# A change to a kernel

A Trainium2 kernel in raw Bass. Each change is traced through the code before it is run; then its result is given, and at the end why.

## The inputs

From the reference program:

~~~python
D_MODEL = 2048
BATCH = 1
SEQ = 512
DEPTH = 1
CHUNK = 64
D_RWKV = D_MODEL // 2
D_HGRN = D_MODEL - D_RWKV
RWKV_HEAD = 64
RWKV_HEADS = D_RWKV // RWKV_HEAD
DECAY_RANK = max(32, int(round(1.8 * D_RWKV ** 0.5 / 32)) * 32)
A_RANK = max(32, int(round(1.8 * D_RWKV ** 0.5 / 32)) * 32)
VRES_RANK = max(32, int(round(1.3 * D_RWKV ** 0.5 / 32)) * 32)
HGRN_EXPAND = 128
HGRN_HEADS = D_HGRN // HGRN_EXPAND
HGRN_HEAD_V = D_HGRN // HGRN_HEADS
RWKV_COLS = 4 * D_RWKV + DECAY_RANK + A_RANK
HGRN_COLS = 4 * D_HGRN
IN_COLS = RWKV_COLS + HGRN_COLS
ALPHA = (2 * DEPTH) ** 0.25
BETA = (8 * DEPTH) ** -0.25
LN_EPS = 1e-5
GN_EPS = 64e-5
RMS_EPS = 1e-5
LB_FLOOR = 1e-30
DEPTH_2 = 2
Q_BLOCK = 128
N_MIXERS = 2
EPS = 1e-6
A_HEADS = 16
A_NOPE = 128
A_ROPE = 64
A_QK = A_NOPE + A_ROPE
A_V = 128
A_Q_LORA = 512
A_KV_LORA = 512
A_WIDTH = A_HEADS * A_V
A_IN = A_Q_LORA + A_KV_LORA + A_ROPE + A_WIDTH
ROPE_THETA = 10000.0
B_HEADS = 8
B_HD = 128
B_V = 2 * B_HD
def setup_inputs(seed=0):
    out = dict(first_inputs(seed))
    for name, value in second_inputs(seed + 1).items():
        if name != "x":
            out[name + "_2"] = value
    return out
def setup_inputs(seed=0):
    import zlib
    import numpy as np
    out = dict(_drawn_inputs(seed))
    spreads = {}
    factors = {'w_decay_up': 8.0,
     'a0': 5.928,
     'k_k': 8.0,
     'k_a': 5.586,
     'ln_x_w': 5.898,
     'ln_x_b': 8.0,
     'g_norm_w': 4.612,
     'a_norm_2': 8.0,
     'a_q_norm_2': 8.0,
     'a_kv_norm_2': 8.0,
     'a_q_gain_2': 8.0,
     'a_k_gain_2': 8.0,
     'b_norm_2': 3.537,
     'b_q_gain_2': 6.818,
     'b_k_gain_2': 6.805,
     'b_lambda_q2_2': 11.087,
     'b_subln_2': 62.168,
     'b_lambda_k1_2': 4.473}
    for name, (base, spread) in spreads.items():
        noise = np.random.default_rng([zlib.crc32(name.encode()), seed]).standard_normal(out[name].shape)
        drawn = base * np.exp(spread * noise) if base else spread * noise
        out[name] = __import__('jax').numpy.asarray(drawn.astype(out[name].dtype))
    for name, factor in factors.items():
        out[name] = (out[name] * factor).astype(out[name].dtype)
    return out
~~~

## The kernel

This version passes the check below. Parts that the changes do not touch are left out, as marked.

~~~python
from contextlib import ExitStack
import numpy as np
import concourse.bass as bass
from concourse import mybir
ACT = mybir.ActivationFunctionType
ALU = mybir.AluOpType
AX = mybir.AxisListType
F32 = mybir.dt.float32
F32R = mybir.dt.float32r
I32 = mybir.dt.int32
P = 128
SEQ = 512
D_MODEL = 2048
KB = D_MODEL // P
TB = SEQ // P
D_RWKV = D_HGRN = D_MODEL // 2
CHUNK = 64
NC_R = SEQ // CHUNK
PAIRS = D_RWKV // P
# ... lines 20 to 64 left out
LEVELS = (2, 4, 8, 16, 32)
H_LEVELS = (64, 32, 16, 8, 4, 2, 1)
# ... lines 67 to 104 left out
CH_EYE, CH_LEVEL = 0, 2 * P
CH_RESET = CH_LEVEL + P * len(H_LEVELS)
CH_END = CH_RESET + SEQ
class Steps:
    def __init__(self, sem, names):
        self.sem, self.order, self.at = sem, names.split(), 0
        self.n = len(self.order)
        assert len(set(self.order)) == self.n
    def done(self, name, turn=0):
        return turn * self.n + (self.order.index(name) + 2)
    def mark(self, name):
        assert self.order[self.at % self.n] == name, (self.order[self.at % self.n], name)
        self.at += 1
        return self.sem
# ... lines 119 to 122 left out
    def after(self, turns=1):
        return turns * self.n + 1
T_LORA = 0
T_RWKV = T_LORA + 1
T_HGRN = T_RWKV + 4 * PAIRS
# ... lines 128 to 138 left out
    def take(self, name, cols, dtype=F32):
        t = self.nc.alloc_sbuf_tensor_at(name, [P, cols], dtype, offset=self.at)
        self.at += -(-4 * cols // 32) * 32
        assert self.at <= self.end, (name, self.at - self.end)
        return t
    def over(self, name, other_start, cols, dtype=F32):
        return self.nc.alloc_sbuf_tensor_at(name, [P, cols], dtype, offset=other_start)
def tokens(ap, width):
    return ap.rearrange("p (c t) -> p c t", t=width)
# ... lines 148 to 154 left out
def build(nc, io):
    stack = ExitStack()
    with stack:
        sem = lambda name: stack.enter_context(nc.semaphore(name))
        steps_of = {"pe": [], "act": [], "dve": []}
        def steps(name, names):
            steps_of[name.split("_")[-1]].append(sem(name))
            return Steps(steps_of[name.split("_")[-1]][-1], names)
# ... lines 163 to 165 left out
        proj = [stack.enter_context(nc.psum_tensor(f"proj{b}", [P, 512], F32)) for b in range(4)]
        work = [stack.enter_context(nc.psum_tensor(f"work{b}", [P, 512], F32)) for b in range(4)]
# ... lines 168 to 206 left out
        tile_free = sem("tile_free")
# ... lines 208 to 234 left out
        def split_weights(pool):
            def split(s, unit, turn, pieces=PIECES):
# ... lines 237 to 242 left out
                for q in range(pieces):
                    pool.wait_ge(hi_done, PIECES * unit + q + 1)
                    pool.tensor_tensor(part(lo_v, s, q), part(raw_v, s, q), part(hi_v, s, q).bitcast(F32),
                                       ALU.subtract).then_inc(w_split, 1)
# ... lines 247 to 346 left out
        def start_act(act):
            for n in range(KB):
                act.wait_ge(S1_PE.sem, S1_PE.done(f"x{n}"))
                act.activation(x_blocks(0, n), tokens(work[n % 4][:, :], P), ACT.Copy).then_inc(S1_ACT.mark(f"hi{n}"), 1)
            act.wait_ge(S1_PE.sem, S1_PE.done("par1"))
            act.activation(par1[:, 0:N1], work[0][:, 0:N1], ACT.Copy).then_inc(S1_ACT.mark("par1"), 1)
            act.wait_ge(S1_PE.sem, S1_PE.done("par2"))
            act.activation(par2[:, 0:N2], work[1][:, 0:N2], ACT.Copy).then_inc(S1_ACT.mark("par2"), 1)
            act.wait_ge(S1_ACT.sem, S1_ACT.done("par1"))
            act.activation(half1[:, 0:N1], par1[:, 0:N1], ACT.Copy, scale=0.5).then_inc(S1_ACT.mark("half1"), 1)
            act.wait_ge(S1_DVE.sem, S1_DVE.done("lb_d"))
            act.activation(lbt[:, 16:24], lbt[:, 8:16], ACT.Exp).then_inc(S1_ACT.mark("e_lb"), 1)
            act.wait_ge(S1_DVE.sem, S1_DVE.done("lb_rest"))
            act.activation(lbt[:, 56:64], lbt[:, 40:48], ACT.Ln, scale=2.0 ** 60).then_inc(S1_ACT.mark("l_floor"), 1)
            act.activation(lbs[:, 8:16], lbt[:, 48:56], ACT.Ln).then_inc(S1_ACT.mark("l_rest"), 1)
            stage_end(act, 1, [(S1_ACT.sem, S1_ACT.after())])
        def start_dve(dve):
            for n in range(KB):
                dve.wait_ge(S1_ACT.sem, S1_ACT.done(f"hi{n}"))
                dve.tensor_tensor(x_blocks(1, n), tokens(work[n % 4][:, :], P), x_blocks(0, n).bitcast(F32),
                                  ALU.subtract).then_inc(S1_DVE.mark(f"lo{n}"), 1)
# ... lines 368 to 372 left out
            dve.tensor_tensor(lbt[:, 8:16], logits, lbt[:, 0:8], ALU.subtract).then_inc(S1_DVE.mark("lb_d"), 1)
# ... lines 374 to 378 left out
            dve.tensor_tensor(lbt[:, 0:8], lbt[:, 32:40], lbt[:, 32:40], ALU.subtract).then_inc(S1_DVE.mark("lb"), 1)
# ... lines 380 to 387 left out
            dve.tensor_tensor(lbs[:, 16:24], lbs[:, 8:16], lbs[:, 0:8], ALU.subtract).then_inc(S1_DVE.mark("l_diff"), 1)
            stage_end(dve, 1, [(S1_DVE.sem, S1_DVE.after())])
        RSQRT = "half_bits guess rx rh rw rv ry sx sh out_"
        def rsqrt_steps(dve, steps, turn, scratch, y, w, out, tag=""):
            n = out.shape[1]
            x, h = (scratch[:, k * n:(k + 1) * n] for k in range(2))
            done = lambda ins, name: ins.then_inc(steps.mark(tag + name), 1)
# ... lines 395 to 426 left out
            run(rsqrt_steps(*args))
        def tagged(tag):
            return " ".join(tag + s for s in RSQRT.split())
        lv = lambda text: " ".join(text.format(m) for m in LEVELS)
        ch = lambda text, n=NC_R: " ".join(text.format(c) for c in range(n))
        PR_PE = steps("prep_pe", "lin ss bonus inv")
        PR_ACT = steps("prep_act", "lora ta tw sq einc eneg eexc")
# ... lines 434 to 442 stand in the diff
        lora_tanh = sem("lora_tanh")
        a2 = Arena(nc, stage2_start, nc.sbuf_usable_end)
        Y0 = 516
        y = a2.take("y", 4 * Y0)
        sh = tokens(a2.take("shifted", 4 * SEQ)[:, :], SEQ)
        ar = a2.take("ar", 2 * SEQ)[:, :].rearrange("p (c x t) -> p c x t", c=NC_R, x=2)
        b_s = a2.take("b_scaled", SEQ)
        k_s = a2.take("k_scaled", SEQ)
        nb = a2.take("tri_b", 2 * SEQ)[:, :].rearrange("p (c x t) -> p c x t", c=NC_R, x=2)
        nk = a2.take("tri_k", 2 * SEQ)[:, :].rearrange("p (c x t) -> p c x t", c=NC_R, x=2)
# ... lines 453 to 455 left out
        a_gate, log_w, k_mod, bonus, log_l, e_exc, e_inc, e_neg, kk, gate, diff, sq_k = (
            a2.take(f"rw_{n}", SEQ)[:, :] for n in ("a_gate", "log_w", "k_mod", "bonus", "log_l", "e_exc", "e_inc",
                                                    "e_neg", "kk", "gate", "diff", "sq_k"))
        wa = a2.take("wa", SEQ)
        lora_s = a2.take("lora_s", P)
        st = a2.take("state", 2 * 64)
        st_d = a2.take("state_decayed", 64)
        as_s = a2.take("as_s", 64)
        u_s = a2.take("u_s", 64)
# ... lines 465 to 472 stand in the diff
        R_, K_, V_, Z_ = range(4)
        mask_ar = c_rwkv[:, CR_AR:CR_AR + P].rearrange("p (x t) -> p x t", x=2)
        c32 = lambda c: slice(c * 32, (c + 1) * 32)
        pair_cols = lambda b: slice(b * P, (b + 1) * P)
        c64 = lambda c: slice(c * 64, (c + 1) * 64)
        def rwkv_project(pe, p, tiles):
            for j in tiles:
                yield from project(pe, U_RWKV + 8 * p + 2 * j, T_RWKV + 4 * p + j, j, U_RWKV + 2 * j)
        def rwkv_pe(pe):
            run(rwkv_project(pe, 0, (R_, K_)))
# ... lines 483 to 502 left out
            stage_end(pe, 2, [(RW_PE.sem, RW_PE.after(PAIRS))])
        def rwkv_prep_pe(pe, p):
# ... lines 505 to 517 left out
            pe.matmul(work[2][:, :], head_ones, rk, start=True, stop=True).then_inc(PR_PE.mark("bonus"), 1)
# ... lines 519 to 522 left out
            mm.then_inc(PR_PE.mark("inv"), 1)
        def rwkv_within_pe(pe, p):
            need = lambda steps, name: pe.wait_ge(steps.sem, steps.done(name, p))
            hold = lambda: pe.sem_inc(pe_waited, 1)
            yield 8
            for name, left, banks in (("AB", b_s, (3, 1)), ("AK", k_s, (0, 2))):
                for half in range(2):
# ... lines 530 to 538 left out
                    mm.then_inc(RW_PE.mark(f"{name}{half}"), 1)
            for name, src, bank, free in (("Bs", b_s, 0, "mK0"), ("Vs", sh[:, V_], 3, "mB0"), ("Ks", k_s, 1, "mB1")):
# ... lines 541 to 543 left out
                mm.then_inc(RW_PE.mark(name), 1)
            yield 4
            need(RW_ACT, "Bs")
            for m in LEVELS:
                need(RW_DVE, f"T{m // 2}")
                hold()
                for c in range(NC_R):
                    for hs in HEADS:
                        mm = pe.matmul(work[0][hs, c64(c)], nb[hs, c, 0], tri[hs, c64(c)], start=True, stop=True)
                mm.then_inc(RW_PE.mark(f"Y{m}"), 1)
                yield 2
                need(RW_DVE, f"Y{m}")
                hold()
                for c in range(NC_R):
                    for hs in HEADS:
                        _, odd = halves(tri_t[hs, c64(c)], m)
                        mm = pe.matmul(work[2][hs, c32(c)], y_m[hs, c64(c)], odd, start=True, stop=True)
                mm.then_inc(RW_PE.mark(f"X{m}"), 1)
                yield 2
        def rwkv_chunks_pe(pe, p, prep, before_state=2):
# ... lines 564 to 570 stand in the diff
                for hs in HEADS:
                    mm = pe.matmul(work[3][hs, c64(NC_R - 1)], nk[hs, c, 0], v_t[hs, c64(c)], start=True, stop=(c == 0))
                if c:
                    need(RW_DVE, f"S{c - 1}")
                    for hs in HEADS:
                        mm = pe.matmul(work[3][hs, c64(NC_R - 1)], ar[hs, c, 0], st[hs, old], start=False, stop=True)
                mm.then_inc(RW_PE.mark(f"AS{c}"), 1)
# ... lines 578 to 588 stand in the diff
                if c < NC_R - 1:
                    for hs in HEADS:
                        pe.matmul(work[0][hs, 128:192], b_t[hs, c64(c)], u_s[hs, :], start=True, stop=False)
                        mm = pe.matmul(work[0][hs, 128:192], k_t[hs, c64(c)], v_t[hs, c64(c)], start=False, stop=True)
                    mm.then_inc(RW_PE.mark(f"S{c}"), 1)
                for hs in HEADS:
                    if c:
                        pe.matmul(work[3][hs, c64(c)], ar[hs, c, 1], st[hs, old], start=True, stop=False)
                    pe.matmul(work[3][hs, c64(c)], nb[hs, c, 1], u_s[hs, :], start=(c == 0), stop=False)
                    mm = pe.matmul(work[3][hs, c64(c)], nk[hs, c, 1], v_t[hs, c64(c)], start=False, stop=True)
                mm.then_inc(RW_PE.mark(f"O{c}"), 1)
# ... lines 600 to 603 left out
            mm.then_inc(RW_PE.mark("back"), 1)
        def rwkv_act(act):
            act.wait_ge(LORA_DVE.sem, LORA_DVE.done("zero_y"))
            tile_done(act, U_LORA + 1)
            act.activation(yt(0), proj[3][:, :], ACT.Copy).then_inc(tile_free, 1)
            act.wait_ge(LORA_DVE.sem, LORA_DVE.done("s"))
            act.activation(wa[0:RANK, :], wa[0:RANK, :], ACT.Tanh).then_inc(lora_tanh, 1)
            def take_tiles(p, tiles):
                for j in tiles:
                    tile_done(act, U_RWKV + 8 * p + 2 * j + 1)
                    act.activation(yt(j), proj[j][:, :], ACT.Copy).then_inc(tile_free, 1)
            take_tiles(0, (R_, K_))
            act.wait_ge(lora_tanh, 1)
            run(rwkv_prep_act(act, 0))
# ... lines 618 to 628 stand in the diff
            need = lambda steps, name: act.wait_ge(steps.sem, steps.done(name, p))
            act.activation(lora_s[:, :], lora[:, bass.ds(p * P, P)], ACT.Copy).then_inc(PR_ACT.mark("lora"), 1)
            need(PR_PE, "lin")
            act.activation(a_gate, work[1][:, :], ACT.Tanh, bias=h1("a0", p), scale=0.5).then_inc(PR_ACT.mark("ta"), 1)
            act.activation(log_w, work[2][:, :], ACT.Tanh, bias=h1("w0", p), scale=0.5).then_inc(PR_ACT.mark("tw"), 1)
            yield
            need(PR_DVE, "kx")
# ... lines 636 to 638 left out
            act.activation(e_inc, log_l, ACT.Exp).then_inc(PR_ACT.mark("einc"), 1)
            act.activation(e_neg, log_l, ACT.Exp, scale=-1.0).then_inc(PR_ACT.mark("eneg"), 1)
            yield
            need(PR_DVE, "Lx")
            act.activation(e_exc, e_exc, ACT.Exp).then_inc(PR_ACT.mark("eexc"), 1)
        def turn_heads(act, dst, bank):
            for q in range(2):
                for h in range(2):
                    ins = act.activation(dst.rearrange("p (b q d) -> p b q d", q=2, d=64)[HEADS[h], :, q],
                                         work[bank][:, :].rearrange("p (b h d) -> p b h d", h=2, d=64)[HEADS[q], :, h],
                                         ACT.Copy)
            return ins
        def rwkv_within_act(act, p):
            need = lambda steps, name: act.wait_ge(steps.sem, steps.done(name, p))
            for name, dst, bank in (("Bs", b_t[:, :], 0), ("Vs", v_t[:, :], 3), ("Ks", k_t[:, :], 1)):
                need(RW_PE, name)
# ... lines 655 to 663 stand in the diff
                need(RW_DVE, f"S{c - 1}")
                old = slice((c % 2) * 64, (c % 2) * 64 + 64)
                act.activation(st_d[:, :], st[:, old], ACT.Copy, scale=ends[:, c:c + 1])\
                   .then_inc(RW_ACT.mark(f"Sd{c}"), 1)
            run(prep)
            yield
            need(RW_DVE, "gcen")
            act.activation(g_sq, g_cen, ACT.Square).then_inc(RW_ACT.mark("gsq"), 1)
            need(RW_PE, "back")
            turn_heads(act, g_out, 0).then_inc(RW_ACT.mark("back"), 1)
# ... lines 674 to 676 left out
        def rwkv_dve(dve):
            for j in range(4):
                ins = dve.memset(y[:, j * Y0:j * Y0 + 1], 0.0)
            ins.then_inc(LORA_DVE.mark("zero_y"), 1)
            dve.wait_ge(tile_free, T_LORA + 1)
            dve.wait_ge(LORA_DVE.sem, LORA_DVE.done("zero_y"))
            dve.tensor_tensor(diff, y_prev(0), yt(0), ALU.subtract).then_inc(LORA_DVE.mark("d"), 1)
# ... lines 684 to 693 left out
            stage_end(dve, 2, [(RW_DVE.sem, RW_DVE.after(PAIRS))])
        def shift(dve, p, j, steps, name):
            dve.wait_ge(tile_free, T_RWKV + 4 * p + j + 1)
            dve.wait_ge(steps.sem, steps.so_far(p))
            dve.tensor_tensor(diff, y_prev(j), yt(j), ALU.subtract).then_inc(steps.mark("d_" + name), 1)
# ... lines 699 to 702 left out
        def rwkv_prep_dve(dve, p):
            need = lambda steps, name: dve.wait_ge(steps.sem, steps.done(name, p))
            chain = lambda: dve.wait_ge(PR_DVE.sem, PR_DVE.so_far(p))
            done = lambda ins, name: ins.then_inc(PR_DVE.mark(name), 1)
# ... lines 707 to 758 left out
            done(dve.tensor_copy(ends, tokens(e_inc, 64)[:, :, 63]), "ends")
            done(dve.scalar_tensor_tensor(ar[:, :, 0, :], tokens(kk, 64), -1.0, tokens(e_exc, 64),
                                          ALU.mult, ALU.mult), "A")
            done(dve.tensor_tensor(ar[:, :, 1, :], tokens(sh[:, R_], 64), tokens(e_inc, 64), ALU.mult), "R")
            yield
            yield from shift(dve, p, V_, PR_DVE, "v")
        def rwkv_within_dve(dve, p):
            need = lambda steps, name: dve.wait_ge(steps.sem, steps.done(name, p))
            chain = lambda: dve.wait_ge(RW_DVE.sem, RW_DVE.so_far(p))
            done = lambda ins, name: ins.then_inc(RW_DVE.mark(name), 1)
# ... lines 769 to 788 left out
            for n, m in enumerate(LEVELS):
# ... lines 790 to 794 left out
                if n == 0:
                    need(RW_ACT, "tz")
                    done(dve.scalar_tensor_tensor(gate, gate, 1.0, sh[:, Z_], ALU.add, ALU.mult), "zz")
                need(RW_PE, f"X{m}")
                _, odd = halves(tri_t, m)
                chain()
                done(dve.tensor_tensor(odd, odd, work[2][:, 0:SEQ // 2].rearrange("p (x m) -> p x m", m=m),
                                       ALU.add), f"X{m}")
                if m < LEVELS[-1]:
                    chain()
                    done(dve.transpose(tri, tri_t), f"T{m}")
        def rwkv_chunks_dve(dve, p, prep):
# ... lines 807 to 812 stand in the diff
                chain()
                done(dve.tensor_copy(as_s[:, :], work[3][:, c64(NC_R - 1)]), f"AS{c}")
                run(prep, PREP_DVE_OPS[c][0])
                need(RW_PE, f"U{c}")
                if c:
                    need(RW_PE, f"O{c - 1}")
                done(dve.tensor_copy(u_s[:, :], work[0][:, 64:128]), f"U{c}")
                run(prep, PREP_DVE_OPS[c][1])
                if c == NC_R - 1:
                    break
                need(RW_PE, f"S{c}")
# ... lines 824 to 888 left out
        def out_split_act(act, st_, blocks):
            for k in blocks:
                act.activation(st_.o_hi[k], st_.source[:, k], ACT.Copy).then_inc(st_.hi.mark(f"hi{k}"), 1)
        def out_split_dve(dve, st_, blocks):
            for k in blocks:
                dve.wait_ge(st_.hi.sem, st_.hi.done(f"hi{k}"))
                dve.tensor_tensor(st_.o_lo[k], st_.source[:, k], st_.o_hi[k].bitcast(F32),
                                  ALU.subtract).then_inc(st_.lo.mark(f"lo{k}"), 1)
        FIRST, LAST = range(UNIT_KB), range(UNIT_KB, KB)
        def flat(ap):
            return ap.rearrange("p a t -> p (a t)")
        o_hi4 = tokens(nc.alloc_sbuf_tensor_at("o_hi4", [P, KB * SEQ], F32R, offset=stage_start)[:, :], SEQ)
        o_lo4 = tokens(nc.alloc_sbuf_tensor_at("o_lo4", [P, KB * SEQ], F32R, offset=o_start)[:, :], SEQ)
        OUT1 = OutStage("out1", 4, U_OUT1, T_OUT1, mix_v, *([v[:, b] for b in range(KB)] for v in (o_hi4, o_lo4)))
# ... lines 903 to 910 stand in the diff
            hg_steps.append(f"Q{m} K{m}")
            hg_steps.append("att" if n == 0 else "m{0} a{0}".format(H_LEVELS[n - 1]))
        hg_steps.append("m1 a1 S1 S2 S3 ms " + RSQRT + " o1 out")
        HG_DVE = steps("hg_dve", " ".join(hg_steps))
        hgrn_consts = sem("hgrn_consts")
        a3 = Arena(nc, stage_start + 4 * UNIT_KB * SEQ, nc.sbuf_usable_end)
        c_hgrn = a3.take("c_hgrn", CH_END)
        hy = a3.take("hy", 4 * SEQ)
        hyt = tokens(hy[:, :], SEQ)
        sig = a3.take("sig", 2 * SEQ)
# ... lines 921 to 930 left out
        HQ, HZ, HF, HI = range(4)
        def in_pairs(v):
            return v.rearrange("p (g q t) -> p g q t", q=2, t=P)
        def straight_and_back(v):
            v = in_pairs(v)
            return v[:, :, 0], v[:, :, 1, ::-1]
# ... lines 937 to 957 left out
        def hgrn_mix_pe(pe, h, before=12):
            need = lambda steps, name: pe.wait_ge(steps.sem, steps.done(name, h))
            yield 2
            pe.wait_ge(HG_DVE.sem, HG_DVE.after(h))
            pe.wait_ge(tile_free, T_HGRN + 4 * h + HI + 1)
# ... lines 963 to 1009 left out
            mm.then_inc(HG_PE.mark("inv"), 1)
        def hgrn_act(act):
            act.preload_act_table_set("natural_log_exp_and_others")
            act.dma_start(c_hgrn[:, :], io["c_hgrn"]).then_inc(hgrn_consts, 16)
            def take_tiles(h):
                for j in range(4):
                    tile_done(act, U_HGRN + 8 * h + 2 * j + 1)
                    if j == HI:
                        for q, out in enumerate(straight_and_back(hyt[:, j])):
                            ins = act.activation(out, in_pairs(proj[j][:, :])[:, :, q], ACT.Copy)
                    else:
                        ins = act.activation(hyt[:, j], proj[j][:, :], ACT.Copy)
                    ins.then_inc(tile_free, 1)
            take_tiles(0)
            with act.Fori(1, H_HEADS) as i:
                hgrn_mix_act(act, i - 1)
                take_tiles(i)
            hgrn_mix_act(act, H_HEADS - 1)
            OUT1.hi.marked_in_loop(UNIT_KB)
            stage_end(act, 3, [(HG_ACT.sem, HG_ACT.after(H_HEADS))])
        def hgrn_mix_act(act, h):
            need = lambda steps, name: act.wait_ge(steps.sem, steps.done(name, h))
            chain = lambda: act.wait_ge(HG_ACT.sem, HG_ACT.so_far(h))
            step = lambda name, out, in_, func, **kw: act.activation(out, in_, func, **kw)\
# ... lines 1034 to 1062 stand in the diff
            step("ekd", t[7], t[7], ACT.Exp)
            for n, m in enumerate(H_LEVELS):
                need(HG_DVE, f"D{m}")
                d_even, d_odd = halves(de[n % 2][:, :], m)
                e_even, e_odd = halves(work[n % 2][:, :], m)
                act.activation(e_odd, d_odd, ACT.Exp)
                step(f"E{m}", e_even, d_even, ACT.Exp, scale=-1.0)
                if n == 0:
                    need(HG_PE, "kd")
                    step("kd", kd_t[:, :], work[2][:, :], ACT.Copy)
# ... lines 1073 to 1075 left out
            step("osq", t[8], t[7], ACT.Square)
        def hgrn_dve(dve):
            dve.wait_ge(hgrn_consts, 16)
            with dve.Fori(0, H_HEADS) as h:
                hgrn_mix_dve(dve, h)
            OUT1.lo.marked_in_loop(UNIT_KB)
            stage_end(dve, 3, [(HG_DVE.sem, HG_DVE.after(H_HEADS))])
        def hgrn_mix_dve(dve, h):
            need = lambda steps, name: dve.wait_ge(steps.sem, steps.done(name, h))
            chain = lambda: dve.wait_ge(HG_DVE.sem, HG_DVE.so_far(h))
# ... lines 1086 to 1120 stand in the diff
                chain()
                done(dve.tensor_tensor(tokens(de[n % 2][:, :], 2 * m), b,
                                       b[:, :, m - 1:m].to_broadcast([P, SEQ // (2 * m), 2 * m]), ALU.subtract), f"D{m}")
            def add_level(n):
                m = H_LEVELS[n]
                need(HG_PE, f"L{m}")
                chain()
                done(dve.tensor_tensor(tokens(masked[:, :], P), tokens(work[2 + n % 2][:, 0:SEQ // 2], P),
                                       repeat(c_hgrn[:, CH_LEVEL + P * n:CH_LEVEL + P * (n + 1)], TB // 2), ALU.mult),
# ... lines 1130 to 1134 left out
            for n, m in enumerate(H_LEVELS):
# ... lines 1136 to 1144 left out
                for q, e in enumerate(straight_and_back(work[n % 2][:, :])):
                    ins = dve.tensor_tensor(blocks(tokens(ke[n % 2][:, :], P), m, q), blocks(in_pairs(t[2])[:, :, q], m, q),
# ... lines 1147 to 1240 left out
        def out1_dve(dve):
# ... lines 1242 to 1246 left out
            def add_tile(i, j):
# ... lines 1248 to 1260 left out
                dve.tensor_tensor(d4[:, :], res[:, c], work[1][:, :], ALU.subtract).then_inc(d_made, 1)
# ... lines 1262 to 1310 left out
        MLA_BANK = lambda j: (j + 1) % 4
# ... lines 1312 to 1360 left out
        def lat_act(act):
            pos = io["positions_2"]
            act.dma_start(pos_i[:, :], pos.to_broadcast([P, SEQ])).then_inc(pos_loaded, 16)
            act.dma_start(pos_col_i[:, :], pos.rearrange("a (b t) -> t (a b)", t=P), allow_slow_non_contiguous=True)\
               .then_inc(pos_loaded, 16)
            for k in range(KB):
                act.wait_ge(LN_DVE.sem, LN_DVE.done(f"n{k}"))
                act.activation(mix_v[:, k], mix_v[:, k], ACT.Identity, bias=p2("ln_b", k)).then_inc(LN_ACT.mark(f"h{k}"), 1)
                act.wait_ge(LN_ACT.sem, LN_ACT.done(f"h{k}"))
                act.activation(xh[k], mix_v[:, k], ACT.Copy, scale=p2("a_norm", k)).then_inc(LN_ACT.mark(f"hi{k}"), 1)
# ... lines 1371 to 1375 left out
            act.activation(r_all[:, :], work[1][:, :], ACT.Copy).then_inc(LN_ACT.mark("rinv"), 1)
            def gate_tanhs(i):
                for j in range(4):
                    act.wait_ge(tile_free, T_GATE + 4 * i + j + 1)
                    act.activation(g_tanh[j % 2][:, :], g_raw[j % 2][:, :], ACT.Tanh, scale=0.5).then_inc(gate_tanh, 1)
            gate_tanhs(0)
            act.wait_ge(POS.sem, POS.done("clip"))
# ... lines 1383 to 1391 left out
            act.activation(ss_rope[:, :], work[0][:, 0:TB], ACT.Copy).then_inc(POS_ACT.mark("ssp"), 1)
# ... lines 1393 to 1404 left out
        def latent_high(act, blocks):
            for k in blocks:
                act.wait_ge(LN2_DVE.sem, LN2_DVE.done(f"n{k}"))
                act.activation(lat_hi[:, k], normed(k), ACT.Copy).then_inc(LN2_ACT.mark(f"hi{k}"), 1)
        def lat_dve(dve):
            chain = lambda: dve.wait_ge(LN_DVE.sem, LN_DVE.so_far())
            done = lambda ins, name: ins.then_inc(LN_DVE.mark(name), 1)
# ... lines 1412 to 1415 left out
            done(dve.tensor_tensor(n_small[:, 16:20], md, md, ALU.mult), "mm")
# ... lines 1417 to 1455 left out
            done = lambda ins, name: ins.then_inc(POS.mark(name), 1)
# ... lines 1457 to 1543 left out
        def latent_norm(dve, x, name):
            chain = lambda: dve.wait_ge(LN2_DVE.sem, LN2_DVE.so_far())
            done = lambda ins, step: ins.then_inc(LN2_DVE.mark(step), 1)
# ... lines 1547 to 1683 left out
        def mla_scale_pe(pe, p, part):
# ... lines 1685 to 1711 left out
            for h in range(2):
                token_values(pe, work[2 + h], m_small[:, 8 + 4 * h:12 + 4 * h]).then_inc(MA_PE.mark(f"inv{h}"), 1)
            v_by_tokens(1)
        def mla_heads_pe(pe, p, first=6, two=(1, 2)):
            need = lambda steps, name: pe.wait_ge(steps.sem, steps.done(name, p))
            yield first
            for k in pipe:
# ... lines 1719 to 1735 left out
                if 1 <= k <= HB:
# ... lines 1737 to 1742 left out
                    mm.then_inc(MA_PE.mark(f"T{k - 1}"), 1)
# ... lines 1744 to 1761 left out
        def mla_heads_act(act, p, split=lambda blocks: None):
# ... lines 1763 to 1768 left out
            act.activation(m_e[0][:, :], work[2][:, :], ACT.Copy).then_inc(MA_ACT.mark("rows"), 1)
            split(range(3, 4))
            def take_values(h):
                act.wait_ge(tile_free, T_MLA + 7 * p + 5 + h)
                tile_done(act, U_MLA + 4 * p + UNIT_OF[5 + h])
                act.activation(m_vr[h][:, :], proj[MLA_BANK(5 + h)][:, :], ACT.Copy).then_inc(tile_free, 1)
            take_values(0)
            high = lambda out, x, name: act.activation(out, x, ACT.Copy).then_inc(MA_ACT.mark(name), 1)
# ... lines 1777 to 1781 left out
            for h in range(2):
                need(MA_PE, f"vt{h}")
                act.activation(m_vt[h][:, :], work[h][:, :], ACT.Copy).then_inc(MA_ACT.mark(f"vt{h}"), 1)
# ... lines 1785 to 1791 left out
            for k in pipe:
                if k < HB:
                    need(MA_DVE, f"nb{k}")
                    act.activation(m_e[k % 2][:, :], m_sc[k % 2][:, :], ACT.Exp, bias=m_row[:, 2 + k % 2:3 + k % 2],
                                   scale=m_small[:, k:k + 1], accum_out=m_row[:, 4 + k % 2:5 + k % 2])\
# ... lines 1797 to 1805 left out
        def mla_dve(dve):
            take_q_and_k(dve, 0, range(4))
            for h in range(2):
                dve.memset(kr_lo[h][HEADS[1 - h], :].bitcast(F32), 0.0).then_inc(kr_zeroed, 1)
# ... lines 1810 to 1813 left out
        def take_tile(dve, p, j):
# ... lines 1815 to 1821 left out
            if j == 2:
                dve.wait_ge(MA_ACT.sem, MA_ACT.done("sq2", p))
                ins = dve.tensor_scalar(dst, proj[MLA_BANK(j)][:, :], p2("q_rope"), None, ALU.mult)
            else:
                ins = dve.tensor_copy(dst, proj[MLA_BANK(j)][:, :])
            ins.then_inc(tile_free, 1)
# ... lines 1828 to 1830 left out
        def mla_heads_dve(dve, p, take_next, split=lambda blocks: None):
            need = lambda steps, name: dve.wait_ge(steps.sem, steps.done(name, p))
            chain = lambda: dve.wait_ge(MA_DVE.sem, MA_DVE.so_far(p))
            done = lambda ins, name: ins.then_inc(MA_DVE.mark(name), 1)
# ... lines 1835 to 1950 left out
        def norm_b_high(act, blocks):
            for k in blocks:
                act.activation(xh[k], mix_v[:, k], ACT.Copy, scale=p2("b_norm", k)).then_inc(NB_ACT.mark(f"hi{k}"), 1)
        def norm_b_low(dve, blocks):
            for k in blocks:
                dve.wait_ge(NB_ACT.sem, NB_ACT.done(f"hi{k}"))
                dve.scalar_tensor_tensor(xl[k], mix_v[:, k], p2("b_norm", k), xh[k].bitcast(F32),
                                         ALU.mult, ALU.subtract).then_inc(NB_DVE.mark(f"lo{k}"), 1)
# ... lines 1959 to 2035 left out
        def diff_pe(pe):
# ... lines 2037 to 2047 left out
            pe.wait_ge(DP_DVE.sem, DP_DVE.done("l2"))
# ... lines 2049 to 2065 left out
        def diff_scale_pe(pe, p, part):
# ... lines 2067 to 2083 left out
            for c in range(2):
                token_values(pe, work[2 + c], d_small[:, 8 + 4 * c:12 + 4 * c]).then_inc(DI_PE.mark(f"inv{c}"), 1)
            run(part)
        def diff_heads_pe(pe, p):
            need = lambda steps, name: pe.wait_ge(steps.sem, steps.done(name, p))
            for k in dpipe:
# ... lines 2090 to 2100 left out
                if 1 <= k <= TB:
# ... lines 2102 to 2107 left out
                    mm.then_inc(DI_PE.mark(f"T{k - 1}"), 1)
# ... lines 2109 to 2128 left out
        def diff_act(act):
            pos = io["positions_2"]
            act.dma_start(d_pos_i[:, :], pos.to_broadcast([P, SEQ])).then_inc(dpos_loaded, 16)
# ... lines 2132 to 2134 left out
            act.activation(d_r[:, :], work[1][:, :], ACT.Copy).then_inc(NB_ACT.mark("rinv"), 1)
            act.wait_ge(DP_DVE.sem, DP_DVE.done("colcf"))
            for b in range(TB):
                act.activation(dist[:, b], d_pos[:, :], ACT.Abs, bias=d_col[:, b:b + 1]).then_inc(DP_ACT.mark(f"d{b}"), 1)
            act.wait_ge(DP_PE.sem, DP_PE.done("lam"))
            act.activation(lam[:, 2:4], work[2][:, 0:2], ACT.Exp).then_inc(DP_ACT.mark("lexp"), 1)
# ... lines 2141 to 2148 left out
        def diff_heads_act(act, p, before_scores=lambda: None):
# ... lines 2150 to 2155 left out
            act.activation(d_vt[:, 0:SEQ], work[2][:, :], ACT.Copy).then_inc(DI_ACT.mark("rows"), 1)
# ... lines 2157 to 2160 left out
            for c in range(2):
                act.activation(dq_hi[c][:, :], d_q[c][:, :], ACT.Copy).then_inc(DI_ACT.mark(f"hq{c}"), 1)
            def gate_tanh_of(x):
                act.wait_ge(tile_free, T_DIFF + 8 * p + 7 + x)
                act.activation(d_gt[:, :], d_gr[:, :], ACT.Tanh, scale=0.5).then_inc(DI_ACT.mark(f"t{x}"), 1)
            gate_tanh_of(0)
            for c in range(2):
                need(DI_DVE, f"k{c}")
                act.activation(dk_hi[c][:, :], d_k[c][:, :], ACT.Copy).then_inc(DI_ACT.mark(f"hk{c}"), 1)
            before_scores()
            gate_tanh_of(1)
            for k in dpipe:
                if k < TB:
                    for c, x in enumerate("ab"):
# ... lines 2175 to 2177 left out
                        act.activation(d_e[c][:, :], d_sc[c][:, :], ACT.Exp, bias=d_row[:, 2 + c:3 + c],
                                       scale=d_small[:, 4 * c + k:4 * c + k + 1], accum_out=d_row[:, 4 + c:5 + c])\
                           .then_inc(DI_ACT.mark(f"e{x}{k}"), 1)
                if 1 <= k <= TB:
# ... lines 2182 to 2184 left out
                    act.activation(d_pt[:, :], work[2][:, :], ACT.Copy).then_inc(DI_ACT.mark(f"pT{k - 1}"), 1)
                if k >= 2:
                    need(DI_PE, f"V{k - 2}")
                    act.activation(tokens(d_v[:, :], SEQ)[:, :, (k - 2) * P:(k - 1) * P], tokens(work[3][:, 0:256], P),
                                   ACT.Copy).then_inc(DI_ACT.mark(f"o{k - 2}"), 1)
            act.wait_ge(DI_ACT.sem, DI_ACT.so_far(p))
            for x in range(2):
                act.activation(d_sq[x][:, :], d_v[:, x * SEQ:(x + 1) * SEQ], ACT.Square).then_inc(DI_ACT.mark(f"osq{x}"), 1)
        def diff_dve(dve):
# ... lines 2194 to 2196 left out
            done = lambda ins, name: ins.then_inc(DP_DVE.mark(name), 1)
# ... lines 2198 to 2231 left out
        def diff_heads_dve(dve, p, before_scores=lambda: None):
            need = lambda steps, name: dve.wait_ge(steps.sem, steps.done(name, p))
            chain = lambda: dve.wait_ge(DI_DVE.sem, DI_DVE.so_far(p))
            done = lambda ins, name: ins.then_inc(DI_DVE.mark(name), 1)
            gate = lambda x: flat(mix2_v[:, bass.ds(2 * p + x, 1), :])
            rs, nsl = d_small[:, 0:16], d_small[:, 48:56]
            def take(j, dst):
                chain()
                tile_done(dve, U_DIFF + 16 * p + 2 * j + 1)
                dve.tensor_tensor(dst, proj[j % 4][:, :], d_r[:, :], ALU.mult).then_inc(tile_free, 1)
# ... lines 2242 to 2314 left out
        def out3_pe(pe):
            def back(i):
# ... lines 2317 to 2334 left out
        def out3_act(act):
            out_split_act(act, OUT3, LAST)
            with act.Fori(0, KB // 4) as i:
                for b in range(TB):
                    act.wait_ge(OT_PE.sem, OT_PE.done(f"t{b}", i))
                    cols = bass.ds(4 * P * i, 4 * P)
                    act.activation(y_tok_v[:, b, cols], work[b][:, :], ACT.Copy).then_inc(OT_ACT.mark(f"b{b}"), 1)
# ... lines 2342 to 2433 left out
~~~

## The check

Each version is built for the chip and then run in the instruction-level simulator with its race detector on. The run must end, and the outputs must be finite and agree with the reference within bounds. A version can fail by a data race, a semaphore race, a deadlock, NaN or inf, wrong values, a read of memory that it has not written, or a refusal by the build. The simulator fills memory that was never written with NaN and refuses most reads of bytes that still belong to an earlier tile.

## Change 1, to the kernel above

~~~diff
--- before.py
+++ after.py
@@ -434,9 +434,9 @@
         PR_DVE = steps("prep_dve", "d_k s_k kx d_r s_r a lw kt km L rk Lx ss " + RSQRT + " rsx K kkn kka B ends A R d_v s_v")
         RW_PE = steps("rw_pe", "AB0 AB1 AK0 AK1 Bs Vs Ks " + lv("Y{0} X{0}") + " " +
                       ch("AS{0} U{0} S{0} O{0}", NC_R - 1) + " AS7 U7 O7 back")
-        RW_ACT = steps("rw_act", "Bs Vs Ks tz " + " ".join(f"Sd{c}" for c in range(1, NC_R - 1)) + " gsq back")
+        RW_ACT = steps("rw_act", "Bs Vs Ks tz inv0 inv1 " + " ".join(f"Sd{c}" for c in range(1, NC_R - 1)) + " gsq back")
         RW_DVE = steps("rw_dve", "bv mB0 mB1 mK0 mK1 tt1 tt2 T1 d_z s_z " +
-                       lv("Y{0} X{0} T{0}").replace("Y2", "Y2 zz").replace(f" T{LEVELS[-1]}", "") + " " +
+                       lv("Y{0} X{0} T{0}").replace("Y2", "Y2 zz").replace(f" T{LEVELS[-1]}", "") + " zero0 zero1 " +
                        ch("AS{0} U{0} S{0}", NC_R - 1) + " AS7 U7 gmean gcen gvar gvar2 " + tagged("g_") +
                        " on o1 out")
         LORA_DVE = steps("lora_dve", "zero_y d s")
@@ -465,8 +465,11 @@
         small = a2.take("rw_small", 7 * 8)
         ends = small[:, 48:56]
         a2b = Arena(nc, o_start + 4 * PAIRS * SEQ, stage_start)
-        tri, tri_t, y_m, g_cen, g_out, g_sq, rk = (a2b.take(f"rw_{n}", SEQ)[:, :] for n in
-                                                   ("tri", "tri_t", "y_m", "g_cen", "g_out", "g_sq", "rk"))
+        tri_y = a2b.take("rw_tri_y", 2 * SEQ)
+        tri, y_m = tri_y[:, 0:SEQ], tri_y[:, SEQ:2 * SEQ]
+        tri_t, g_cen, g_out, g_sq, rk = (a2b.take(f"rw_{n}", SEQ)[:, :] for n in
+                                         ("tri_t", "g_cen", "g_out", "g_sq", "rk"))
+        both_heads = tri_y[:, :].rearrange("p (c h t) -> p c h t", h=2, t=64)
         HEADS = (slice(0, 64), slice(64, 128))
         yt = lambda j: y[:, j * Y0 + 1:j * Y0 + 1 + SEQ]
         y_prev = lambda j: y[:, j * Y0:j * Y0 + SEQ]
@@ -564,7 +567,6 @@
             need = lambda steps, name: pe.wait_ge(steps.sem, steps.done(name, p))
             hold = lambda: pe.sem_inc(pe_waited, 1)
             need(RW_ACT, "Ks")
-            need(RW_DVE, f"X{LEVELS[-1]}")
             for c in range(NC_R):
                 old = slice((c % 2) * 64, (c % 2) * 64 + 64)
                 hold()
@@ -578,11 +580,11 @@
                 if c in PREP_PE_AT:
                     next(prep, None)
                 yield 1
+                if c == 0:
+                    need(RW_ACT, "inv1")
                 need(RW_DVE, f"AS{c}")
-                hold()
-                for hs in HEADS:
-                    mm = pe.matmul(work[0][hs, 64:128], tri_t[hs, c64(c)], as_s[hs, :], start=True, stop=True)
-                mm.then_inc(RW_PE.mark(f"U{c}"), 1)
+                pe.matmul(work[0][:, 64:128], tri_y[:, c * P:(c + 1) * P], as_s[:, :], start=True, stop=True)\
+                  .then_inc(RW_PE.mark(f"U{c}"), 1)
                 yield before_state
                 need(RW_DVE, f"U{c}")
                 hold()
@@ -618,11 +620,14 @@
             take_tiles(0, (V_, Z_))
             with act.Fori(0, PAIRS - 1) as i:
                 rwkv_within_act(act, i)
-                take_tiles(i + 1, (R_, K_))
+                take_tiles(i + 1, (R_,))
+                rwkv_inverses_act(act, i)
+                take_tiles(i + 1, (K_,))
                 for _ in rwkv_chunks_act(act, i, rwkv_prep_act(act, i + 1)):
                     take_tiles(i + 1, (V_,))
                 take_tiles(i + 1, (Z_,))
             rwkv_within_act(act, PAIRS - 1)
+            rwkv_inverses_act(act, PAIRS - 1)
             run(rwkv_chunks_act(act, PAIRS - 1, iter(())))
             stage_end(act, 2, [(RW_ACT.sem, RW_ACT.after(PAIRS))])
         def rwkv_prep_act(act, p):
@@ -655,9 +660,13 @@
                 turn_heads(act, dst, bank).then_inc(RW_ACT.mark(name), 1)
             need(RW_DVE, "s_z")
             act.activation(gate, sh[:, Z_], ACT.Tanh, scale=0.5).then_inc(RW_ACT.mark("tz"), 1)
+        def rwkv_inverses_act(act, p):
+            act.wait_ge(RW_DVE.sem, RW_DVE.done(f"X{LEVELS[-1]}", p))
+            for h in range(2):
+                act.activation(both_heads[HEADS[h], :, h], tokens(tri_t[HEADS[h], :], 64), ACT.Copy)\
+                   .then_inc(RW_ACT.mark(f"inv{h}"), 1)
         def rwkv_chunks_act(act, p, prep):
             need = lambda steps, name: act.wait_ge(steps.sem, steps.done(name, p))
-            need(RW_DVE, f"X{LEVELS[-1]}")
             for c in range(1, NC_R - 1):
                 if c in PREP_ACT_BEFORE:
                     next(prep, None)
@@ -807,6 +816,8 @@
             need = lambda steps, name: dve.wait_ge(steps.sem, steps.done(name, p))
             chain = lambda: dve.wait_ge(RW_DVE.sem, RW_DVE.so_far(p))
             done = lambda ins, name: ins.then_inc(RW_DVE.mark(name), 1)
+            done(dve.memset(both_heads[HEADS[1], :, 0], 0.0), "zero0")
+            done(dve.memset(both_heads[HEADS[0], :, 1], 0.0), "zero1")
             need(RW_ACT, "Ks")
             for c in range(NC_R):
                 need(RW_PE, f"AS{c}")
@@ -903,8 +914,8 @@
         OUT1.o_hi_at = stage_start
         hl = lambda text: " ".join(text.format(m) for m in H_LEVELS)
         HG_PE = steps("hg_pe", "it kd diag " + hl("L{0}") + " KV O0 O1 O2 O3 ss inv")
-        HG_ACT = steps("hg_act", "e l s af ef lf it k dd e2 l2 eb ekd " + hl("E{0}").replace("E64", "E64 kd") + " o osq")
-        hg_steps = ["clip qz ls lsn mx lf b qh dl kd D64"]
+        HG_ACT = steps("hg_act", "af ef lf dd e2 l2 e l s k it eb ekd " + hl("E{0}").replace("E64", "E64 kd") + " o osq")
+        hg_steps = ["ls lsn clip mx lf b dl qz kd qh D64"]
         for n, m in enumerate(H_LEVELS):
             if n + 1 < len(H_LEVELS):
                 hg_steps.append(f"D{H_LEVELS[n + 1]}")
@@ -1034,29 +1045,30 @@
                 .then_inc(HG_ACT.mark(name), 1)
             t = [x[:, :] for x in ht]
             lb_col = lambda n: lbs[:, bass.ds(8 * n + h, 1)]
+            act.wait_ge(tile_free, T_HGRN + 4 * h + HF + 1)
+            step("af", t[0], hyt[:, HF], ACT.Abs)
+            chain()
+            step("ef", t[0], t[0], ACT.Exp, scale=-1.0)
+            chain()
+            step("lf", t[0], t[0], ACT.Ln, bias=1.0)
             act.activation(flat(o_hi4[:, bass.ds(h, 1), :]), flat(mix_v[:, bass.ds(h, 1), :]), ACT.Copy)\
                .then_inc(OUT1.hi.sem, 1)
+            need(HG_DVE, "ls")
+            step("dd", t[3], t[1], ACT.Abs, bias=lb_col(2))
+            chain()
+            step("e2", t[3], t[3], ACT.Exp, scale=-1.0)
+            chain()
+            step("l2", t[3], t[3], ACT.Ln, bias=1.0)
             need(HG_DVE, "clip")
             step("e", sig[:, :], sig[:, :], ACT.Exp, scale=-1.0)
             chain()
             step("l", sig[:, :], sig[:, :], ACT.Ln, bias=1.0)
             chain()
             step("s", sig[:, :], sig[:, :], ACT.Exp, scale=-1.0)
-            act.wait_ge(tile_free, T_HGRN + 4 * h + HF + 1)
-            step("af", t[0], hyt[:, HF], ACT.Abs)
-            chain()
-            step("ef", t[0], t[0], ACT.Exp, scale=-1.0)
-            chain()
-            step("lf", t[0], t[0], ACT.Ln, bias=1.0)
+            need(HG_DVE, "lsn")
+            step("k", t[2], t[2], ACT.Exp, bias=lb_col(1))
             need(HG_PE, "it")
             step("it", i_t[:, :], work[1][:, :], ACT.Copy)
-            need(HG_DVE, "lsn")
-            step("k", t[2], t[2], ACT.Exp, bias=lb_col(1))
-            step("dd", t[3], t[1], ACT.Abs, bias=lb_col(2))
-            chain()
-            step("e2", t[3], t[3], ACT.Exp, scale=-1.0)
-            chain()
-            step("l2", t[3], t[3], ACT.Ln, bias=1.0)
             need(HG_DVE, "b")
             step("eb", t[6], t[4], ACT.Exp)
             need(HG_DVE, "dl")
@@ -1086,35 +1098,37 @@
             done = lambda ins, name: ins.then_inc(HG_DVE.mark(name), 1)
             t = [x[:, :] for x in ht]
             lb_col = lambda n: lbs[:, bass.ds(8 * n + h, 1)]
+            need(HG_ACT, "lf")
+            chain()
+            done(dve.scalar_tensor_tensor(t[1], hyt[:, HF], 0.0, t[0], ALU.min, ALU.subtract), "ls")
+            chain()
+            for q, out in enumerate(straight_and_back(t[2])):
+                ins = dve.tensor_tensor(out, in_pairs(t[1])[:, :, q], in_pairs(hyt[:, HF])[:, :, q], ALU.subtract)
+            done(ins, "lsn")
             dve.wait_ge(tile_free, T_HGRN + 4 * h + 2)
-            chain()
             done(dve.tensor_scalar(sig[:, :], hy[:, 0:2 * SEQ], -40.0, None, ALU.max), "clip")
             dve.wait_ge(OUT1.hi.sem, h + 2)
             part = lambda v: flat(v[:, bass.ds(h, 1), :])
             dve.tensor_tensor(part(o_lo4), part(mix_v), part(o_hi4).bitcast(F32), ALU.subtract).then_inc(OUT1.lo.sem, 1)
+            need(HG_ACT, "dd")
+            dve.wait_ge(HG_DVE.sem, HG_DVE.done("lsn", h))
+            done(dve.tensor_scalar(t[1], t[1], lb_col(1), lb_col(0), ALU.add, ALU.max), "mx")
+            need(HG_ACT, "l2")
+            chain()
+            done(dve.tensor_tensor(t[1], t[1], t[3], ALU.add), "lf")
+            chain()
+            done(dve.tensor_tensor_scan(t[4], c_hgrn[:, CH_RESET:CH_RESET + SEQ], t[1], 0.0, ALU.mult, ALU.add), "b")
+            chain()
+            ends = tokens(t[4], P)[:, :, P - 1:P].to_broadcast([P, TB, P])
+            done(dve.tensor_tensor(tokens(t[7], P), ends, tokens(t[4], P), ALU.subtract), "dl")
             need(HG_ACT, "s")
             done(dve.tensor_tensor(sig[:, :], sig[:, :], hy[:, 0:2 * SEQ], ALU.mult), "qz")
-            need(HG_ACT, "lf")
-            done(dve.scalar_tensor_tensor(t[1], hyt[:, HF], 0.0, t[0], ALU.min, ALU.subtract), "ls")
-            chain()
-            for q, out in enumerate(straight_and_back(t[2])):
-                ins = dve.tensor_tensor(out, in_pairs(t[1])[:, :, q], in_pairs(hyt[:, HF])[:, :, q], ALU.subtract)
-            done(ins, "lsn")
-            need(HG_ACT, "dd")
-            done(dve.tensor_scalar(t[1], t[1], lb_col(1), lb_col(0), ALU.add, ALU.max), "mx")
-            need(HG_ACT, "l2")
-            chain()
-            done(dve.tensor_tensor(t[1], t[1], t[3], ALU.add), "lf")
-            chain()
-            done(dve.tensor_tensor_scan(t[4], c_hgrn[:, CH_RESET:CH_RESET + SEQ], t[1], 0.0, ALU.mult, ALU.add), "b")
-            need(HG_ACT, "eb")
-            done(dve.tensor_tensor(t[5], sig[:, 0:SEQ], t[6], ALU.mult), "qh")
-            ends = tokens(t[4], P)[:, :, P - 1:P].to_broadcast([P, TB, P])
-            done(dve.tensor_tensor(tokens(t[7], P), ends, tokens(t[4], P), ALU.subtract), "dl")
             need(HG_ACT, "ekd")
             for q, left in enumerate(straight_and_back(t[7])):
                 ins = dve.tensor_tensor(in_pairs(t[9])[:, :, q], in_pairs(t[2])[:, :, q], left, ALU.mult)
             done(ins, "kd")
+            chain()
+            done(dve.tensor_tensor(t[5], sig[:, 0:SEQ], t[6], ALU.mult), "qh")
             def differences(n):
                 m = H_LEVELS[n]
                 b = tokens(t[4], 2 * m)
~~~

### Trace

1. Hunks in diff order.
 - Step names: RW_ACT gains `inv0 inv1`. RW_DVE gains `zero0 zero1` before AS0.
 - Storage: `tri` and `y_m` become halves of `tri_y` [128, 1024], and `both_heads` views it as (c 8, h 2, t 64). The arena order changes.
 - PE chunks: the X32 wait goes. U{c} becomes one 128-row matmul, with a wait on inv1 at c=0 and no `hold()`.
 - ACT: R is taken, then the inverses are copied, then K is taken. The X32 wait moves into `rwkv_inverses_act`.
 - DVE chunks: two memsets are added.
 - HGRN: HG_ACT and HG_DVE orders change. The ACT and DVE streams are rearranged over t[0] to t[7] and sig.

2. Space. Seven SEQ-wide buffers stood in `a2b` before. Now there are 2 + 5 = 7, all multiples of 32 bytes, so the end address is unchanged.

3. Shape and meaning of U. `both_heads[HEADS[0], :, 0]` puts head 0's chunk c at columns 128c to 128c+63, partitions 0 to 63. Head 1 goes to columns 128c+64 to 128c+127, partitions 64 to 127. For c=0 the stationary slice is columns 0:128, for c=3 384:512, for c=7 896:1024. With the other two blocks zero this is block-diagonal. `as_s` [128, 64] gives `work[0][:, 64:128]`, equal to the two old 64-row products. Both sides of the ACT copy are [64, 8, 64]. M=128 and N=64 fit one bank.

4. Who writes all of `tri_y` before U0? The memsets cover partitions 64:128 at h=0 and 0:64 at h=1. The copies cover the complements. PE waits for `inv1`, whose count includes inv0. It then waits for AS0, marked after zero0 and zero1, with `chain()` before AS0. All four quarters are written, and this closes for c=0 and every later c.

5. Do the memsets destroy live `tri` or `y_m`? Y32 on PE reads tri and X32 on PE reads y_m. DVE X32 has `need(RW_PE, "X32")` and `chain()` before it, so those reads and the earlier DVE writes have finished before the memsets. X32 itself may be in flight, but it touches only `tri_t` and work[2]. The ACT copies wait for DVE X32, carry the same order, and touch disjoint quarters.

6. Reuse in the next pair. DVE waits for U7 of pair p before rewriting tri, so the last `tri_y` read is closed. ACT's reads of `tri_t` end before PE U0, which DVE also awaits. Whether unprinted preparation code uses `tri` or `y_m` as scratch during chunks cannot be told; the named steps in view do not.

7. What did PE's removed X32 wait guard? AS0 reads `nk` and `v_t` and writes work[3]. PE already waited for DVE Y32, which is later in order than mK1, and `need(RW_ACT, "Ks")` covers v_t and the read of bank 3. DVE X32 meanwhile reads work[2], another bank. U0 writes work[0], whose Y32 data DVE has consumed by its Y32 mark.
 Could preparation of p+1 on PE write work[2] while DVE X32 reads it? Its "lin" result lands in work[1] and work[2] and needs ACT's `lora_s`. ACT makes that copy inside `rwkv_chunks_act`, now after `rwkv_inverses_act`, which waited for X32. That orders it as far as the printed lines show; the body of the PE preparation is left out.

8. Accumulation bits. The Trainium skill (PSUM page) says a starting matmul clears bits over its bank and the quadrants it writes. U{c} now clears all four quadrants at once. The S{c-1} groups in columns 128:192 are complete and already read, because AS{c} waited for DVE S{c-1}. Nothing open is cut.
 The lost `hold()` increments `pe_waited`, for which no waiter is printed. One matmul follows the waits here.

9. Tile takes. The order of tile_free increments is still R, K, V, Z. ACT takes K only after X32. Can X32 wait on K being taken? PE projects V into proj[2] and Z into proj[3], freed by the previous pair. The levels need Z of pair p, taken before this pair. DVE's K shift belongs to preparation inside the chunks, after X32. No cycle appears.

10. RW marks: tz, inv0, inv1, Sd1 on ACT, and X32, zero0, zero1, AS0 on DVE, match the strings. The last pair calls the inverses as well.

11. HGRN marks. ACT issues af ef lf dd e2 l2 e l s k it eb ekd. DVE issues ls lsn clip mx lf b dl qz kd qh. Both equal the new strings, and D64 follows.

12. HGRN cycle check for one head. ACT makes lf alone, then copies o_hi, then waits for ls. DVE needs only lf for ls. It then does lsn and clip, and its OUT1 wait of h+2 is met by the copy issued before ACT's ls wait. ACT finishes dd, e2, l2, then e, l, s after clip, so DVE's mx, lf, b, dl proceed on l2. ACT then gets b and dl, and DVE gets s and ekd. Nothing circles. Head 0, a middle head and head 7 behave alike.

13. HGRN data. dd reads t[1] after ls. mx overwrites t[1] after dd and after DVE's own lsn is waited for by name, so both readers are done. k reads t[2] after lsn. kd reads k, and ekd's count is later than k. dl reads b after `chain()`. qh reads t[6], covered by ekd being later than eb, and qz is covered by `chain()`. ACT e follows clip. clip has no chain, but ls and lsn chained past the whole previous head, whose `out` reads the gate in sig.

14. Earlier af. ACT now writes t[0] at head start, without clip's guard on the previous head's DVE work. Is t[0] still being read? The printed DVE reader is ls of the previous head, long awaited by ACT. The tail "ms … o1 out" is left out, and printed tail operands are t[7] and t[8]. dd writes t[3] only after ls, itself chained past that tail. This is open only on the unseen tail.

15. Implied waits. A consumer using "kd" for qz still gets it, since qz precedes kd. One using "kd" for qh would now be short, but the O matmuls come after level marks later than qh. One using ACT "k" to cover "it" would lose it, and none is printed.

16. Weighing. No printed line yields a fault. The riskiest new access is the full-height read of `tri_y` at U0, closed by `need(RW_ACT, "inv1")` with `need(RW_DVE, "AS0")`. The remaining doubt is a race on t[0] with the unprinted HGRN tail. The forecast is a pass.

Verdict before the run: it passes the check (chance of passing: 77 in 100).

### Result

The version passed the check. It also gave the right result on a Trainium2 chip.

## Why change 1 passed

A near version failed with a data race:

~~~text
RaceCondition: Single-core race (core 0)
READ(hg_tmp4_112) without proper synchronization with prior op WRITE(hg_tmp4_112) which is DVE instruction #839, but this READ is only synchronized with DVE instructions through #838.
Prior Instruction I-14926 : DVE TensorScalarPtr wait:S[hg_dve]>=R[DVE_tmp_14923] out=[dt.float32@hg_tmp4_112_set:[[512, 128], [1, 512]]] in=[dt.float32@c_hgrn_105_set+1152:[[1664, 128], [1, 512]], 0, dt.float32@hg_tmp1_109_set:[[512, 128], [1, 512]]] op0=AluOpType.mult reverse0=False op1=AluOpType.add reverse1=False apply_transpose=False is_tensor_scalar_addr=False is_scalar_tensor_tensor=True is_tensor_tensor_scan=True negate_second_output=False  update:S[hg_dve]++1
[cut]
~~~

From that version to this one:

~~~diff
--- before.py
+++ after.py
@@ -1119,4 +1119,5 @@
             chain()
             done(dve.tensor_tensor_scan(t[4], c_hgrn[:, CH_RESET:CH_RESET + SEQ], t[1], 0.0, ALU.mult, ALU.add), "b")
+            chain()
             ends = tokens(t[4], P)[:, :, P - 1:P].to_broadcast([P, TB, P])
             done(dve.tensor_tensor(tokens(t[7], P), ends, tokens(t[4], P), ALU.subtract), "dl")
~~~

The near version breaks the new HGRN order at `dl`, which reads `t[4]` directly after the scan marked "b" writes it, on the same VectorE queue. In the kernel before the change, `need(HG_ACT, "eb")` stood between them. ScalarE issues `eb` only after `need(HG_DVE, "b")`, so that wait also proved the scan complete. The change moves `dl` ahead of `qh` and drops the VectorE wait for `eb`; the later wait for `ekd` comes after `dl`. Its protection is now the `chain()` after the scan, which waits for every VectorE mark so far, "b" included.

The near version differs only by lacking that line. Its last wait before `dl` is the `chain()` before the scan, which reaches no further than the "lf" add. The message fits: the prior write is the scan into `hg_tmp4_112`, instruction #839, and the read is synchronized only through #838. The message is cut before it names the reader, which is likely `dl`.

The rule comes from the message and from the Trainium skill's VectorE page, which says the drain does not make a same-engine read after write safe and reports stale tails on trn2. The near version on a chip: not run. The version with the wait passed in the simulator and gave the right result on the chip.

The trace in hindsight. The forecast was right. Step 13 decided it with "dl reads b after `chain()`", though it never noted that the old cover was `need(HG_ACT, "eb")`. Step 16 ranked the `tri_y` read at U0 as riskiest. The near run shows a failure only at the `t[4]` read; removing the U0 waits was not run.

Step 7 partly rested on the left-out PE preparation body, steps 6 and 14 on unseen uses of `tri`, `y_m` and `t[0]`, step 9 on unprinted projection code, step 13 on the unprinted `out`, and step 15 on unprinted consumers. The pass settles for the simulator that none of those doubts was a fault it detects.

To carry over. When VectorE instructions are reordered, check whether a wait on another engine's mark, now moved away, had also ordered a VectorE read after the VectorE write just before it, and find the wait that replaces it.
